# A change to a kernel

A Trainium2 kernel in Tile. Each change is traced through the code before it is run; then its result is given, and at the end why.

## The inputs

From the reference program:

~~~python
D_MODEL = 1024
BATCH = 1
SEQ = 256
DEPTH = 2
N_A_LAYERS = DEPTH // 2
N_B_LAYERS = DEPTH - N_A_LAYERS
EPS = 1e-6
D_RNN = D_MODEL
RG_HEADS = 4
RG_BLOCK = D_RNN // RG_HEADS
CONV_W = 4
RG_C = 8.0
HEAD_DIM = 128
N_HEADS = D_MODEL // HEAD_DIM
D_ATT = N_HEADS * HEAD_DIM
MOBA_BLOCK = 256
MOBA_TOPK = 3
Q_CHUNK = 16
NEG_INF = -1e30
kernel_name = 'hawk_moba_yoco_hybrid'
_drawn_inputs = setup_inputs
def setup_inputs(seed: int = 0) -> dict:
    key = jax.random.key(seed)
    ks = jax.random.split(key, 24)
    f32 = jnp.float32
    def nrm(k, shape, scale):
        return scale * jax.random.normal(k, shape, f32)
    a0 = jax.random.uniform(ks[12], (N_A_LAYERS, D_RNN), f32, 0.9, 0.999)
    s0 = a0 ** (1.0 / RG_C)
    return {
        'x': nrm(ks[0], (BATCH, SEQ, D_MODEL), 1.0),
        'c': nrm(ks[1], (BATCH, D_MODEL), 1.0),
        'mod_w': nrm(ks[2], (DEPTH, D_MODEL, 3 * D_MODEL), 0.5 * D_MODEL ** -0.5),
        'mod_b': nrm(ks[3], (DEPTH, 3 * D_MODEL), 0.02),
        'norm_g': 1.0 + nrm(ks[4], (DEPTH, D_MODEL), 0.02),
        'rg_w_in': nrm(ks[5], (N_A_LAYERS, D_MODEL, 2 * D_RNN), D_MODEL ** -0.5),
        'rg_conv_w': nrm(ks[6], (N_A_LAYERS, CONV_W, D_RNN), CONV_W ** -0.5),
        'rg_conv_b': nrm(ks[7], (N_A_LAYERS, D_RNN), 0.01),
        'rg_w_a': nrm(ks[8], (N_A_LAYERS, RG_HEADS, RG_BLOCK, RG_BLOCK), RG_BLOCK ** -0.5),
        'rg_b_a': nrm(ks[9], (N_A_LAYERS, D_RNN), 0.01),
        'rg_w_x': nrm(ks[10], (N_A_LAYERS, RG_HEADS, RG_BLOCK, RG_BLOCK), RG_BLOCK ** -0.5),
        'rg_b_x': nrm(ks[11], (N_A_LAYERS, D_RNN), 0.01),
        'rg_lambda': jnp.log(s0) - jnp.log1p(-s0),
        'rg_w_out': nrm(ks[13], (N_A_LAYERS, D_RNN, D_MODEL), D_RNN ** -0.5),
        'kv_norm_g': 1.0 + nrm(ks[14], (D_MODEL,), 0.02),
        'kv_mod_w': nrm(ks[15], (D_MODEL, 2 * D_MODEL), 0.5 * D_MODEL ** -0.5),
        'kv_mod_b': nrm(ks[16], (2 * D_MODEL,), 0.02),
        'w_kv': nrm(ks[17], (D_MODEL, 2 * D_ATT), D_MODEL ** -0.5),
        'att_w_in': nrm(ks[18], (N_B_LAYERS, D_MODEL, 2 * D_ATT), D_MODEL ** -0.5),
        'att_w_out': nrm(ks[19], (N_B_LAYERS, D_ATT, D_MODEL), D_ATT ** -0.5),
        'final_norm_g': 1.0 + nrm(ks[20], (D_MODEL,), 0.02),
    }
def setup_inputs(seed=0):
    import zlib
    import numpy as np
    out = dict(_drawn_inputs(seed))
    spreads = {}
    factors = {'norm_g': 8.0,
     'rg_conv_b': 7.406,
     'rg_b_a': 8.0,
     'rg_b_x': 8.0,
     'kv_norm_g': 8.0,
     'kv_mod_b': 8.0,
     'final_norm_g': 2.957}
    for name, (base, spread) in spreads.items():
        noise = np.random.default_rng([zlib.crc32(name.encode()), seed]).standard_normal(out[name].shape)
        drawn = base * np.exp(spread * noise) if base else spread * noise
        out[name] = jnp.asarray(drawn.astype(out[name].dtype))
    for name, factor in factors.items():
        out[name] = (out[name] * factor).astype(out[name].dtype)
    return out
~~~

## The kernel

This version passes the check below.

~~~python
import math
from contextlib import ExitStack
import concourse.bass as bass
import concourse.tile as tile
from concourse import mybir
from concourse.masks import make_identity
from concourse._compat import with_exitstack
F32 = mybir.dt.float32
F32R = mybir.dt.float32r
BF16 = mybir.dt.bfloat16
I32 = mybir.dt.int32
AF = mybir.ActivationFunctionType
ALU = mybir.AluOpType
AX = mybir.AxisListType
P = 128
D = 1024
KT = D // P
S = 256
ST = S // P
NH = 8
EPS = 1e-6
NEG = -1e30
NRAW = 11
NSPL = 3
NAHEAD = 2
NWARM = 30
MOD_ON_PE = {"m0", "mk", "g0"}
@with_exitstack
def kernel_body(ctx: ExitStack, tc: tile.TileContext, x, c, mod_w, mod_b, norm_g,
                       rg_w_in, rg_conv_w, rg_conv_b, rg_w_a, rg_b_a, rg_w_x, rg_b_x,
                       rg_lambda, rg_w_out, kv_norm_g, kv_mod_w, kv_mod_b, w_kv,
                       att_w_in, att_w_out, final_norm_g, out):
    nc = tc.nc
    V, A, PE, G = nc.vector, nc.scalar, nc.tensor, nc.gpsimd
    const = ctx.enter_context(tc.tile_pool(name="const", bufs=1))
    act = ctx.enter_context(tc.tile_pool(name="act", bufs=1))
    small = ctx.enter_context(tc.tile_pool(name="small", bufs=2))
    tmp = ctx.enter_context(tc.tile_pool(name="tmp", bufs=2))
    rawp = ctx.enter_context(tc.tile_pool(name="rawp", bufs=NRAW))
    splp = ctx.enter_context(tc.tile_pool(name="splp", bufs=NSPL))
    accp = ctx.enter_context(tc.tile_pool(name="accp", bufs=6, space=bass.MemoryType.PSUM))
    psp = ctx.enter_context(tc.tile_pool(name="psp", bufs=2, space=bass.MemoryType.PSUM))
    x, c, out = x[0], c[0], out[0]
    w_in, w_out = rg_w_in[0], rg_w_out[0]
    aw_in, aw_out = att_w_in[0], att_w_out[0]
    def rows(w, kt0, n):
        return w[kt0 * P:(kt0 + n) * P, :].rearrange("(k p) n -> p k n", p=P)
    def cols(w, c0, n):
        return w[:, c0:c0 + n].rearrange("(k p) n -> p k n", p=P)
    loads = []
    def want(name, shape, *src):
        loads.append((name, shape, src))
    def want_cols(nm, w, c0):
        for q in range(2):
            want(f"{nm}_{q}", [P, 4, 256], cols(w[q * 512:(q + 1) * 512], c0, 256))
    def want_rows(nm, w, k0=0, k1=KT):
        for k in range(k0, k1):
            want(f"{nm}_{k}", [P, D], w[k * P:(k + 1) * P, :])
    def want_pair(nm, w, i):
        want(f"{nm}_{i}", [P, 2, 512], rows(w, 2 * i, 2))
    for i in range(4):
        if i == 0:
            for k in range(2):
                want(f"m0h0_{k}", [P, KT, P], cols(mod_w[0], k * P, P))
                want(f"m0c0_{k}", [P, KT, P], cols(mod_w[0], D + k * P, P))
                want_rows("wu", w_in[:, 0:D], k, k + 1)
        else:
            want_cols(f"m0h{i}", mod_w[0], i * 256)
            want_cols(f"m0c{i}", mod_w[0], D + i * 256)
            want_rows("wu", w_in[:, 0:D], 2 * i, 2 * i + 2)
        want_pair("wga", w_in[:, D:D + 512], i)
    for j in range(2):
        want_cols(f"wg{2 + j}", w_in, D + (2 + j) * 256)
        for h in (2 * j, 2 * j + 1):
            want(f"wax{h}", [P, 4, 256], rg_w_a[0, h].rearrange("(k p) n -> p k n", p=P),
                 rg_w_x[0, h].rearrange("(k p) n -> p k n", p=P))
    want_rows("g0", mod_w[0][:, 2 * D:])
    for n in range(2):
        for q in range(4):
            want_pair(f"wo{n}", w_out[:, n * 512:(n + 1) * 512], q)
    for i in range(4):
        want_cols(f"mkh{i}", kv_mod_w, i * 256)
        want_cols(f"mkc{i}", kv_mod_w, D + i * 256)
        want_rows("wv", w_kv[:, D:], 2 * i, 2 * i + 2)
        want_pair("wka", w_kv[:, 0:512], i)
    for i in range(2, 4):
        want_cols(f"wk{i}", w_kv, i * 256)
    for i in range(4):
        want_cols(f"m1h{i}", mod_w[1], i * 256)
        want_cols(f"m1c{i}", mod_w[1], D + i * 256)
        want_rows("wgb", aw_in[:, D:], 2 * i, 2 * i + 2)
        want_pair("wqa", aw_in[:, 0:512], i)
    for i in range(2, 4):
        want_cols(f"wq{i}", aw_in, i * 256)
    want_rows("g1", mod_w[1][:, 2 * D:])
    for n in range(2):
        for q in range(4):
            want_pair(f"wo2{n}", aw_out[:, n * 512:(n + 1) * 512], q)
    index = {l[0]: i for i, l in enumerate(loads)}
    weights = [l[0] for l in loads if l[0][0] == "w"]
    windex = {n: i for i, n in enumerate(weights)}
    halves = {}
    got = {}
    def get(name):
        top = min(index[name] + NRAW, len(loads) - 1)
        while len(got) <= top:
            n, shape, src = loads[len(got)]
            t = rawp.tile(shape, F32, tag="raw", name=n)
            for i, sc in enumerate(src):
                nc.sync.dma_start(t if len(src) == 1 else t[:, 2 * i:2 * i + 2], sc)
            got[n] = t
        return got[name]
    def split_into(raw, hi, lo):
        A.copy(hi, raw)
        V.tensor_sub(lo, raw, hi.bitcast(F32))
    def wsplit(name):
        while len(halves) <= min(windex[name] + NAHEAD, len(weights) - 1):
            n = weights[len(halves)]
            t = get(n)
            shape = list(t.shape)
            hi = splp.tile(shape, F32R, tag="whi", name=n + "_hi")
            lo = splp.tile(shape, F32R, tag="wlo", name=n + "_lo")
            split_into(t, hi, lo)
            halves[n] = hi, lo
        return halves[name]
    def bank(name):
        return accp.tile([P, 512], F32, tag="acc", name=name)
    def pbank(name):
        return psp.tile([P, 512], F32, tag="ps", name=name)
    def mm3(o, ah, al, mh, ml, start, stop):
        PE.matmul(o, ah, mh, start=start, stop=False, skip_group_check=True)
        PE.matmul(o, ah, ml, start=False, stop=False, skip_group_check=True)
        PE.matmul(o, al, mh, start=False, stop=stop, skip_group_check=True)
    def gemm_T(banks, wh, wl, hh, hl, kt):
        for m in range(2 * len(banks)):
            gemm_m(banks, m, wh, wl, hh, hl, kt)
    def gemm_m(banks, m, wh, wl, hh, hl, kt):
        sl = slice(m * P, (m + 1) * P)
        mm3(banks[m // 2][:, (m % 2) * S:(m % 2 + 1) * S], wh[:, sl], wl[:, sl], hh[:, kt], hl[:, kt],
            kt == 0 and m % 2 == 0, kt == KT - 1)
    def proj_cols(name, hh, hl):
        b = bank("pj_" + name)
        for q in range(2):
            wh, wl = wsplit(f"{name}_{q}")
            for k in range(4):
                gemm_T([b], wh[:, k], wl[:, k], hh, hl, 4 * q + k)
        return b
    def pair_T(banks, name, hh, hl, i):
        wh, wl = wsplit(f"{name}_{i}")
        for k in range(2):
            gemm_T(banks, wh[:, k], wl[:, k], hh, hl, 2 * i + k)
    c8 = const.tile([KT, P], F32, name="c8")
    nc.sync.dma_start(c8, c.rearrange("(k p) -> k p", p=P))
    xr = act.tile([P, ST, D], F32, tag="xr", name="xr", bufs=2)
    for s in range(ST):
        nc.sync.dma_start(xr[:, s], x[s * P:(s + 1) * P, :])
    ones = const.tile([P, P], F32, name="ones")
    V.memset(ones, 1.0)
    ident = const.tile([P, P], F32, name="ident")
    make_identity(nc, ident)
    wm = pbank("warm")
    def warm(n):
        for _ in range(n):
            PE.matmul(wm[:, 0:P], ones, ones, start=True, stop=True)
    warm(7)
    maskf = const.tile([P, P], F32, name="maskf")
    G.memset(maskf, 0.0)
    G.affine_select(maskf, maskf, pattern=[[-1, P]], compare_op=ALU.is_ge, fill=NEG, base=0, channel_multiplier=1)
    pa = const.tile([64, P], F32, name="pa")
    pb = const.tile([88, P], F32, name="pb")
    G.dma_start(pa[0:48], mod_b.rearrange("l (k p) -> (l k) p", p=P))
    G.dma_start(pa[48:64], norm_g.rearrange("l (k p) -> (l k) p", p=P))
    G.dma_start(pb[0:32], rg_conv_w[0].rearrange("j (k p) -> (j k) p", p=P))
    for i, t in enumerate((rg_conv_b, rg_b_a, rg_b_x, rg_lambda)):
        G.dma_start(pb[32 + 8 * i:40 + 8 * i], t[0].rearrange("(k p) -> k p", p=P))
    G.dma_start(pb[64:72], kv_norm_g.rearrange("(k p) -> k p", p=P))
    G.dma_start(pb[72:88], kv_mod_b.rearrange("(k p) -> k p", p=P))
    sela = const.tile([P, 1], F32, name="sela")
    V.memset(sela, 0.0)
    selb = const.tile([P, 2, P], F32, name="selb")
    V.memset(selb, 0.0)
    for j in range(4):
        V.memset(sela[32 * j:32 * j + 1, :], 1.0)
        V.memset(selb[32 * j:32 * j + 1, j // 2], 1.0)
    pt = pbank("pt_c")
    PE.transpose(pt[:, 0:KT], c8, ident[0:KT, 0:KT])
    cT = const.tile([P, KT], F32, name="cT")
    V.tensor_copy(cT, pt[:, 0:KT])
    th = small.tile([P, KT], F32, name="cth")
    A.activation(th, cT, AF.Tanh, scale=0.5)
    V.scalar_tensor_tensor(th, th, 1.0, cT, ALU.add, ALU.mult)
    csT = const.tile([P, KT], F32, name="csT")
    V.tensor_scalar(csT, th, 0.5, None, ALU.mult)
    csB = const.tile([P, KT, 32], F32, name="csB")
    V.tensor_copy(csB, csT.unsqueeze(2).broadcast_to([P, KT, 32]))
    warm(NWARM)
    def rstd_of(ss, nm):
        n = ss.shape[-1]
        v = small.tile([P, n], F32, tag="rv", name="rv_" + nm)
        V.tensor_scalar(v, ss, 1.0 / D, EPS, ALU.mult, ALU.add)
        y = small.tile([P, n], F32, tag="ry", name="ry_" + nm)
        V.tensor_scalar(y.bitcast(I32), v.bitcast(I32), -0.5, float(0x5f3759df), ALU.mult, ALU.add)
        nv = small.tile([P, n], F32, tag="rn", name="rn_" + nm)
        V.tensor_scalar(nv, v, -0.5, None, ALU.mult)
        t = small.tile([P, n], F32, tag="rt", name="rt_" + nm)
        for _ in range(3):
            V.tensor_mul(t, y, y)
            V.tensor_mul(t, t, nv)
            V.scalar_tensor_tensor(y, t, 1.5, y, ALU.add, ALU.mult)
        return y
    def sumsq(row, ss, nm):
        sq = tmp.tile([P, D], F32, tag="xn", name="sq_" + nm, bufs=2)
        A.activation(sq, row, AF.Square, accum_out=ss)
    def norm_T(row, rstd, xnT, s, nm):
        xn = tmp.tile([P, D], F32, tag="xn", name="xn_" + nm, bufs=2)
        V.tensor_scalar(xn, row, rstd, None, ALU.mult)
        for q in range(2):
            ps = pbank(f"tp_{nm}{q}")
            for k in range(4):
                PE.transpose(ps[:, k * P:(k + 1) * P], xn[:, (4 * q + k) * P:(4 * q + k + 1) * P], ident)
            A.copy(xnT[:, 4 * q:4 * q + 4, s * P:(s + 1) * P], ps.rearrange("p (k n) -> p k n", n=P))
    def mod_part(nm, tag, parts):
        n = parts[0][0][0].shape[-1]
        part = tmp.tile([P, 2 * n], F32, tag="part", name=f"part{tag}")
        if nm in MOD_ON_PE:
            gv = pbank(f"gv{tag}")
            for w in range(2):
                for kt, (t, j) in enumerate(parts[w]):
                    q = kt % 4
                    PE.matmul(gv[32 * q:32 * q + 32, w * n:w * n + n], csB[:, kt, :], t[:, j, :],
                              start=(kt < 4), stop=(kt >= 4), tile_position=(0, 32 * q), skip_group_check=True)
            A.copy(part, gv[:, 0:2 * n])
            return part, sela
        for w in range(2):
            acc = part[:, w * n:w * n + n]
            for kt, (t, j) in enumerate(parts[w]):
                if kt == 0:
                    A.activation(acc, t[:, j], AF.Identity, scale=csT[:, 0:1])
                else:
                    V.scalar_tensor_tensor(acc, t[:, j], csT[:, kt:kt + 1], acc, ALU.mult, ALU.add)
        return part, ones[:, 0:1]
    def mod_h(nm, k0, n, parts, xnT, hi, lo, gain, bias1, bias):
        tag = f"{nm}{k0}"
        part, sv = mod_part(nm, tag, parts)
        cp = pbank(f"mc_{tag}")
        for k in range(2 * n):
            PE.matmul(cp[:, k:k + 1], part[:, k * P:(k + 1) * P], sv, start=True, stop=True, skip_group_check=True)
        sl = slice(k0, k0 + n)
        sh = small.tile([P, 2], F32, tag="sh", name=f"sh{tag}")
        gg = small.tile([P, 2], F32, tag="gg", name=f"gg{tag}")
        V.tensor_add(gg[:, 0:n], cp[:, n:2 * n], bias1[:, sl])
        V.tensor_mul(gg[:, 0:n], gg[:, 0:n], gain[:, sl])
        V.tensor_add(sh[:, 0:n], cp[:, 0:n], bias[:, sl])
        for k in range(n):
            hr = tmp.tile([P, S], F32, tag="hr", name=f"hr{tag}{k}", bufs=4)
            A.activation(hr, xnT[:, k0 + k], AF.Identity, bias=sh[:, k:k + 1], scale=gg[:, k:k + 1])
            split_into(hr, hi[:, k0 + k], lo[:, k0 + k])
    def mod_pair(nm, i, *args):
        parts = [[(get(f"{nm}{w}{i}_{r}"), j) for r in range(2) for j in range(4)] for w in "hc"]
        mod_h(nm, 2 * i, 2, parts, *args)
    def mod_one(nm, i, k, *args):
        parts = [[(get(f"{nm}{w}{i}_{k}"), j) for j in range(KT)] for w in "hc"]
        mod_h(nm, 2 * i + k, 1, parts, *args)
    def mod_gate(nm, src):
        gb = act.tile([P, D], F32, tag="gateB", name="gate_" + nm)
        row = const.tile([1, D], F32, tag="row", name="row_" + nm)
        G.dma_start(row, src)
        G.partition_broadcast(gb, row)
        if nm in MOD_ON_PE:
            gv = pbank("gv" + nm)
            for i in range(4):
                for k in range(2):
                    t = get(f"{nm}_{2 * i + k}")
                    for n in range(2):
                        j = 2 * n + k
                        PE.matmul(gv[32 * j:32 * j + 32, :], csB[:, 2 * i + k, :], t[:, n * 512:(n + 1) * 512],
                                  start=(i == 0), stop=(i == 3), tile_position=(0, 32 * j), skip_group_check=True)
            part = tmp.tile([P, 512], F32, tag="part", name="part" + nm)
            A.copy(part, gv)
            args = [(selb[:, n], part) for n in range(2)]
        else:
            acc = tmp.tile([P, D], F32, tag="rr", name="macc" + nm, bufs=1)
            for kt in range(KT):
                t = get(f"{nm}_{kt}")
                if kt == 0:
                    A.activation(acc, t, AF.Identity, scale=csT[:, 0:1])
                else:
                    V.scalar_tensor_tensor(acc, t, csT[:, kt:kt + 1], acc, ALU.mult, ALU.add)
            args = [(ones, acc[:, n * 512:(n + 1) * 512]) for n in range(2)]
        for n in range(2):
            ps = pbank(f"gt{nm}{n}")
            PE.matmul(ps, *args[n], start=True, stop=True)
            V.tensor_add(gb[:, n * 512:(n + 1) * 512], ps, gb[:, n * 512:(n + 1) * 512])
        return gb
    xnT = act.tile([P, KT, S], F32, tag="xnT", name="xnT0")
    ssx = small.tile([P, ST], F32, name="ssx")
    for s in range(ST):
        sumsq(xr[:, s], ssx[:, s:s + 1], f"a{s}")
    get("m0h0_0")
    rstd = rstd_of(ssx, "a")
    for s in range(ST):
        norm_T(xr[:, s], rstd[:, s:s + 1], xnT, s, f"a{s}")
        warm(3)
    pt = pbank("pt_a")
    PE.transpose(pt[:, 0:64], pa, ident[0:64, 0:64])
    paT = const.tile([P, 64], F32, name="paT")
    V.tensor_copy(paT, pt[:, 0:64])
    modbT = paT[:, 0:48].rearrange("p (l w k) -> p l w k", l=2, w=3)
    normT = paT[:, 48:64].rearrange("p (l k) -> p l k", l=2)
    b1T = const.tile([P, 2, KT], F32, name="b1T")
    V.tensor_scalar(b1T, modbT[:, :, 1, :], 1.0, None, ALU.add)
    h0_h = act.tile([P, KT, S], F32R, tag="hAh", name="h0_hi")
    h0_l = act.tile([P, KT, S], F32R, tag="hAl", name="h0_lo")
    ub = [bank(f"u{i}") for i in range(4)]
    gb = [bank(f"ga{i}") for i in range(2)]
    args0 = (xnT, h0_h, h0_l, normT[:, 0], b1T[:, 0], modbT[:, 0, 0])
    def u_rows(*kts):
        w = [wsplit(f"wu_{kt}") for kt in kts]
        for m in range(KT):
            for kt, (wh, wl) in zip(kts, w):
                gemm_m(ub, m, wh, wl, h0_h, h0_l, kt)
    mod_one("m0", 0, 0, *args0)
    mod_one("m0", 0, 1, *args0)
    u_rows(0)
    mod_pair("m0", 1, *args0)
    u_rows(1)
    pair_T(gb, "wga", h0_h, h0_l, 0)
    pt = pbank("pt_b")
    PE.transpose(pt[:, 0:88], pb, ident[0:88, 0:88])
    pbT = const.tile([P, 88], F32, name="pbT")
    V.tensor_copy(pbT, pt[:, 0:88])
    cwT = pbT[:, 0:32].rearrange("p (j k) -> p j k", j=4)
    cbT = pbT[:, 32:40]
    baT = pbT[:, 40:48]
    hbx = const.tile([P, KT], F32, name="hbx")
    V.tensor_scalar(hbx, pbT[:, 48:56], 0.5, None, ALU.mult)
    lamT = pbT[:, 56:64]
    kvnT = pbT[:, 64:72]
    kvbT = pbT[:, 72:88].rearrange("p (w k) -> p w k", w=2)
    kvb1T = const.tile([P, KT], F32, name="kvb1T")
    V.tensor_scalar(kvb1T, kvbT[:, 1], 1.0, None, ALU.add)
    nl = const.tile([P, KT], F32, name="nl")
    V.tensor_scalar(nl, lamT, -1.0, None, ALU.mult)
    na = const.tile([P, KT], F32, name="na")
    V.tensor_tensor(na, lamT, nl, ALU.min)
    ee = const.tile([P, KT], F32, name="ee")
    A.activation(ee, na, AF.Exp)
    uu = const.tile([P, KT], F32, name="uu")
    V.tensor_scalar(uu, ee, 1.0, None, ALU.add)
    ln = const.tile([P, KT], F32, name="ln")
    A.activation(ln, uu, AF.Ln)
    um = const.tile([P, KT], F32, name="um")
    V.tensor_scalar(um, uu, -1.0, None, ALU.add)
    V.tensor_sub(um, ee, um)
    ur = const.tile([P, KT], F32, name="ur")
    V.reciprocal(ur, uu)
    V.tensor_mul(um, um, ur)
    V.tensor_add(um, um, ln)
    sp = const.tile([P, KT], F32, name="sp")
    V.scalar_tensor_tensor(sp, nl, 0.0, um, ALU.max, ALU.add)
    p4 = const.tile([P, KT], F32, name="p4")
    n8 = const.tile([P, KT], F32, name="n8")
    V.tensor_scalar(p4, sp, 4.0, None, ALU.mult)
    V.tensor_scalar(n8, sp, -8.0, None, ALU.mult)
    for i in range(1, 4):
        if i < 3:
            mod_pair("m0", i + 1, *args0)
        if i < 3:
            u_rows(2 * i)
            u_rows(2 * i + 1)
        else:
            u_rows(6, 7)
        pair_T(gb, "wga", h0_h, h0_l, i)
    last = []
    def table(i):
        if last:
            tc.add_manual_dep(i.ins, last[0].ins.name, mybir.DependencyInfo(
                mybir.DependencyClass.NoSync, mybir.DependencyReason.DATA), reason="function tables")
        last[:] = [i]
    def silu2(b, sgt, i):
        tg = tmp.tile([P, 512], F32, tag="tg", name=f"tg_{b.name}")
        A.activation(tg, b, AF.Tanh, scale=0.5)
        V.scalar_tensor_tensor(sgt[:, 2 * i:2 * i + 2].rearrange("p k s -> p (k s)"), tg, 1.0, b, ALU.add, ALU.mult)
    sg = act.tile([P, KT, S], F32, tag="sg", name="sg0")
    uc = act.tile([P, KT, S], F32, tag="uc", name="uc")
    for i in range(2):
        silu2(gb[i], sg, i)
    def conv(m):
        u = ub[m // 2][:, (m % 2) * S:(m % 2 + 1) * S]
        A.activation(uc[:, m], u, AF.Identity, bias=cbT[:, m:m + 1], scale=cwT[:, 3, m:m + 1])
        for sft in range(1, 4):
            V.scalar_tensor_tensor(uc[:, m, sft:], u[:, 0:S - sft], cwT[:, 3 - sft, m:m + 1], uc[:, m, sft:],
                                   ALU.mult, ALU.add)
    for m in range(KT):
        conv(m)
    y_h = act.tile([P, KT, S], F32R, tag="yh", name="y0_hi")
    y_l = act.tile([P, KT, S], F32R, tag="yl", name="y0_lo")
    wg = act.tile([P, KT, S], F32, tag="xr", name="wgx", bufs=2)
    for j in range(2):
        silu2(proj_cols(f"wg{2 + j}", h0_h, h0_l), sg, 2 + j)
        aq = act.tile([P, 8, S], F32, tag=("vr", "kT")[j], name=f"aq{j}")
        ag, qg = aq[:, 0:4], aq[:, 4:8]
        rr = tmp.tile([P, 4, S], F32, tag="rr", name=f"rr{j}", bufs=1)
        js = slice(4 * j, 4 * j + 4)
        for h in range(2):
            d0 = 4 * j + 2 * h
            uh = tmp.tile([P, 2, S], F32R, tag="uh", name=f"uh{d0}")
            ul = tmp.tile([P, 2, S], F32R, tag="ul", name=f"ul{d0}")
            split_into(uc[:, d0:d0 + 2], uh, ul)
            wh, wl = wsplit(f"wax{2 * j + h}")
            pr = bank(f"pa{d0}")
            px = bank(f"px{d0}")
            for w, b in ((0, pr), (2, px)):
                for k in range(2):
                    for m in range(2):
                        sl = slice(m * P, (m + 1) * P)
                        mm3(b[:, m * S:(m + 1) * S], wh[:, w + k, sl], wl[:, w + k, sl], uh[:, k], ul[:, k],
                            k == 0 and m == 0, k == 1)
            tx = tmp.tile([P, 2, S], F32, tag="tg", name=f"tx{d0}")
            for m in range(2):
                dd = slice(d0 + m, d0 + m + 1)
                table(A.activation(rr[:, 2 * h + m], pr[:, m * S:(m + 1) * S], AF.Sigmoid, bias=baT[:, dd]))
            for m in range(2):
                dd = slice(d0 + m, d0 + m + 1)
                table(A.activation(tx[:, m], px[:, m * S:(m + 1) * S], AF.Tanh, bias=hbx[:, dd], scale=0.5))
            V.scalar_tensor_tensor(wg[:, d0:d0 + 2], tx, 1.0, uc[:, d0:d0 + 2], ALU.add, ALU.mult)
        for m in range(4):
            dd = slice(4 * j + m, 4 * j + m + 1)
            table(A.activation(ag[:, m], rr[:, m], AF.Exp, scale=n8[:, dd]))
            table(A.activation(rr[:, m], rr[:, m], AF.Tanh, scale=p4[:, dd]))
        table(A.activation(qg, rr, AF.Sqrt, scale=0.0625))
        V.scalar_tensor_tensor(wg[:, js], ag, 1.0, wg[:, js], ALU.add, ALU.mult)
        V.tensor_mul(wg[:, js], qg, wg[:, js])
        for m in range(4):
            V.tensor_tensor_scan(qg[:, m], ag[:, m], wg[:, 4 * j + m], 0.0, ALU.mult, ALU.add)
        for i in (2 * j, 2 * j + 1):
            sl = slice(2 * i, 2 * i + 2)
            V.tensor_mul(sg[:, sl], qg[:, 2 * i - 4 * j:2 * i - 4 * j + 2], sg[:, sl])
            split_into(sg[:, sl], y_h[:, sl], y_l[:, sl])
    def out_rows(name, hh, hl, done):
        for n in range(2):
            w = {}
            bs = [bank(f"r_{name}{n}{s}") for s in range(ST)]
            order = [(kt, s) for kt in range(KT) for s in range(ST)]
            if n == 1:
                order = [(kt, s) for kt in range(4) for s in range(ST)]
                order += [(kt, s) for s in range(ST) for kt in range(4, KT)]
            for kt, s in order:
                q = kt // 2
                if q not in w:
                    w[q] = wsplit(f"{name}{n}_{q}")
                wh, wl = w[q]
                sl = slice(s * P, (s + 1) * P)
                PE.matmul(bs[s], hh[:, kt, sl], wh[:, kt % 2], start=(kt == 0), stop=False)
                PE.matmul(bs[s], hh[:, kt, sl], wl[:, kt % 2], start=False, stop=False)
                PE.matmul(bs[s], hl[:, kt, sl], wh[:, kt % 2], start=False, stop=(kt == KT - 1))
                if kt == KT - 1:
                    done(n, s, bs[s])
    def resid(gate, src, dst):
        def f(n, s, b):
            sl = slice(n * 512, (n + 1) * 512)
            V.tensor_mul(dst[:, s, sl], b, gate[:, sl])
            V.tensor_add(dst[:, s, sl], dst[:, s, sl], src[:, s, sl])
        return f
    gate0 = mod_gate("g0", mod_b[0:1, 2 * D:3 * D])
    x1 = act.tile([P, ST, D], F32, tag="xr", name="x1", bufs=2)
    out_rows("wo", y_h, y_l, resid(gate0, xr, x1))
    x1T = act.tile([P, KT, S], F32, tag="xnT", name="x1T")
    for s in range(ST):
        ssx = small.tile([P, 1], F32, tag="ss", name=f"ss_b{s}")
        sumsq(x1[:, s], ssx, f"b{s}")
        norm_T(x1[:, s], rstd_of(ssx, f"b{s}"), x1T, s, f"b{s}")
    hk_h = act.tile([P, KT, S], F32R, tag="yh", name="hk_hi")
    hk_l = act.tile([P, KT, S], F32R, tag="yl", name="hk_lo")
    vr = act.tile([P, ST, D], F32, tag="vr", name="vr")
    kT = act.tile([P, NH, S], F32, tag="kT", name="kT")
    def modk(i):
        mod_pair("mk", i, x1T, hk_h, hk_l, kvnT, kvb1T, kvbT[:, 0])
    def copy2(dst, i, b):
        A.copy(dst[:, 2 * i:2 * i + 2].rearrange("p k s -> p (k s)"), b)
    vb = [[bank(f"v{s}{n}") for n in range(2)] for s in range(ST)]
    kb = [bank(f"k{i}") for i in range(2)]
    modk(0)
    for i in range(4):
        if i < 3:
            modk(i + 1)
        for kt in (2 * i, 2 * i + 1):
            wh, wl = wsplit(f"wv_{kt}")
            for s in range(ST):
                ss = slice(s * P, (s + 1) * P)
                for n in range(2):
                    ns = slice(n * 512, (n + 1) * 512)
                    mm3(vb[s][n], hk_h[:, kt, ss], hk_l[:, kt, ss], wh[:, ns], wl[:, ns], kt == 0, kt == KT - 1)
        pair_T(kb, "wka", hk_h, hk_l, i)
    for i in range(2):
        copy2(kT, i, kb[i])
    for s in range(ST):
        for n in range(2):
            A.copy(vr[:, s, n * 512:(n + 1) * 512], vb[s][n])
    for i in range(2, 4):
        copy2(kT, i, proj_cols(f"wk{i}", hk_h, hk_l))
    h1_h = act.tile([P, KT, S], F32R, tag="hAh", name="h1_hi")
    h1_l = act.tile([P, KT, S], F32R, tag="hAl", name="h1_lo")
    sg2 = act.tile([P, KT, S], F32, tag="sg", name="sg2")
    qT = act.tile([P, NH, S], F32, tag="uc", name="qT")
    def mod1(i):
        mod_pair("m1", i, x1T, h1_h, h1_l, normT[:, 1], b1T[:, 1], modbT[:, 1, 0])
    gb = [bank(f"g2{i}") for i in range(4)]
    qb = [bank(f"q{i}") for i in range(2)]
    mod1(0)
    for i in range(4):
        if i < 3:
            mod1(i + 1)
        for kt in (2 * i, 2 * i + 1):
            wh, wl = wsplit(f"wgb_{kt}")
            gemm_T(gb, wh, wl, h1_h, h1_l, kt)
        pair_T(qb, "wqa", h1_h, h1_l, i)
    for i in range(2):
        copy2(qT, i, qb[i])
    for i in range(4):
        silu2(gb[i], sg2, i)
    o_h = act.tile([P, KT, S], F32R, tag="yh", name="o_hi")
    o_l = act.tile([P, KT, S], F32R, tag="yl", name="o_lo")
    scale = 1.0 / math.sqrt(P)
    identb = const.tile([P, P], BF16, name="identb")
    V.tensor_copy(identb, ident)
    maskb = const.tile([P, P], BF16, name="maskb")
    V.tensor_copy(maskb, maskf)
    def attend(h):
        sc = pbank(f"sc{h}")
        PE.matmul(sc[:, 0:P], identb, maskb, start=True, stop=False, skip_group_check=True)
        PE.matmul(sc[:, 2 * P:3 * P], identb, maskb, start=False, stop=False, skip_group_check=True)
        PE.matmul(sc[:, 0:P], qT[:, h, 0:P], kT[:, h, 0:P], start=False, stop=False, skip_group_check=True)
        PE.matmul(sc[:, P:3 * P], qT[:, h, P:S], kT[:, h, :], start=False, stop=True, skip_group_check=True)
        mx = small.tile([P, 2], F32, tag="mx", name=f"mx{h}")
        V.reduce_max(mx[:, 0:1], sc[:, 0:P], axis=AX.X)
        V.reduce_max(mx[:, 1:2], sc[:, P:3 * P], axis=AX.X)
        V.tensor_scalar(mx, mx, -scale, None, ALU.mult)
        pr = tmp.tile([P, 3 * P], F32, tag="uh", name=f"prob{h}")
        sm = small.tile([P, 2], F32, tag="sm", name=f"sm{h}")
        A.activation(pr[:, 0:P], sc[:, 0:P], AF.Exp, bias=mx[:, 0:1], scale=scale, accum_out=sm[:, 0:1])
        A.activation(pr[:, P:], sc[:, P:3 * P], AF.Exp, bias=mx[:, 1:2], scale=scale, accum_out=sm[:, 1:2])
        V.reciprocal(sm, sm)
        A.activation(pr[:, 0:P], pr[:, 0:P], AF.Identity, scale=sm[:, 0:1])
        A.activation(pr[:, P:], pr[:, P:], AF.Identity, scale=sm[:, 1:2])
        pp = pbank(f"pp{h}")
        for t in range(3):
            PE.transpose(pp[:, t * P:(t + 1) * P], pr[:, t * P:(t + 1) * P], ident)
        pT = tmp.tile([P, 3 * P], F32, tag="ul", name=f"pT{h}")
        A.copy(pT, pp[:, 0:3 * P])
        oT = pbank(f"oT{h}")
        hs = slice(h * P, (h + 1) * P)
        PE.matmul(oT[:, 0:S], vr[:, 0, hs], pT[:, 0:S], start=True, stop=False, skip_group_check=True)
        PE.matmul(oT[:, P:S], vr[:, 1, hs], pT[:, S:], start=False, stop=True, skip_group_check=True)
        V.scalar_tensor_tensor(sg2[:, h], oT[:, 0:S], 0.5, sg2[:, h], ALU.mult, ALU.mult)
        split_into(sg2[:, h], o_h[:, h], o_l[:, h])
    for i in range(2):
        attend(2 * i)
        attend(2 * i + 1)
        copy2(qT, 2 + i, proj_cols(f"wq{2 + i}", h1_h, h1_l))
    for h in range(4, 8):
        attend(h)
    gate1 = mod_gate("g1", mod_b[1:2, 2 * D:3 * D])
    fgB = tmp.tile([P, D], F32, tag="a2", name="fgB", bufs=1)
    row = const.tile([1, D], F32, tag="row", name="row_f")
    G.dma_start(row, final_norm_g.rearrange("(o n) -> o n", o=1))
    G.partition_broadcast(fgB, row)
    x2 = act.tile([P, ST, D], F32, tag="xr", name="x2", bufs=2)
    r2 = resid(gate1, x1, x2)
    def fin(n, s, b):
        r2(n, s, b)
        if n == 1:
            ssx = small.tile([P, 1], F32, tag="ss", name=f"ss_f{s}")
            sumsq(x2[:, s], ssx, f"f{s}")
            rstd = rstd_of(ssx, f"f{s}")
            ot = tmp.tile([P, D], F32, tag="xn", name=f"ot{s}", bufs=2)
            V.scalar_tensor_tensor(ot, x2[:, s], rstd, fgB, ALU.mult, ALU.mult)
            nc.sync.dma_start(out[s * P:(s + 1) * P, :], ot)
    out_rows("wo2", o_h, o_l, fin)
_INS = ['x', 'c', 'mod_w', 'mod_b', 'norm_g', 'rg_w_in', 'rg_conv_w', 'rg_conv_b', 'rg_w_a',
        'rg_b_a', 'rg_w_x', 'rg_b_x', 'rg_lambda', 'rg_w_out', 'kv_norm_g', 'kv_mod_w',
        'kv_mod_b', 'w_kv', 'att_w_in', 'att_w_out', 'final_norm_g']
_OUTS = [((1, 256, 1024), 'float32')]
def kernel(**inputs):
    import numpy as _np
    import concourse.bacc as _bacc
    import concourse.tile as _tile
    from concourse import mybir as _mybir
    from concourse.bass_utils import run_bass_kernel_spmd as _run
    nc = _bacc.Bacc("TRN2", target_bir_lowering=False, num_devices=1)
    arrays, args = {}, []
    for name in _INS:
        a = _np.ascontiguousarray(inputs[name])
        arrays[f"in_{name}_dram"] = a
        args.append(nc.dram_tensor(f"in_{name}_dram", a.shape, _mybir.dt.from_np(a.dtype), kind="ExternalInput").ap())
    for i, (shape, dtype) in enumerate(_OUTS):
        dt = _mybir.dt.from_np(_np.dtype(dtype))
        args.append(nc.dram_tensor(f"out_{i}_dram", shape, dt, kind="ExternalOutput").ap())
    with _tile.TileContext(nc) as tc:
        kernel_body(tc, *args)
    r = _run(nc, [arrays], core_ids=[0])
    got = tuple(r.results[0][f"out_{i}_dram"] for i in range(len(_OUTS)))
    return got[0]
~~~

## The check

Each version is built for the chip and then run in the instruction-level simulator with its race detector on. The run must end, and the outputs must be finite and agree with the reference within bounds. A version can fail by a data race, a semaphore race, a deadlock, NaN or inf, wrong values, a read of memory that it has not written, or a refusal by the build. The simulator fills memory that was never written with NaN and refuses most reads of bytes that still belong to an earlier tile. Tile gives a tile its slot at its first write; tiles of one tag take their slots in the order in which the code first writes them, while other ready work may be reordered; a deadlock over slots is found when the kernel is built.

## Change 1, to the kernel above

~~~diff
--- before.py
+++ after.py
@@ -25,21 +25,225 @@
 NAHEAD = 2
 NWARM = 30
 MOD_ON_PE = {"m0", "mk", "g0"}
+class Plan:
+    SETS = {AF.Exp: "e", AF.Tanh: "es", AF.Sigmoid: "s", AF.Sqrt: "q", AF.Ln: "l"}
+    def __init__(self, nc, tc):
+        self.nc, self.tc = nc, tc
+        self.ops, self.slots, self.tiles = [], {}, {}
+    def engine(self, name):
+        return _Recorder(self, name, getattr(self.nc, name))
+    def pool(self, pool, bufs):
+        return _Pool(self, pool, bufs)
+    @staticmethod
+    def _region(ap):
+        t = ap.tensor
+        dims = ap.ap
+        step, p0 = dims[0][0], ap.start_partition()
+        lo = ap.offset - p0 * step if step else ap.offset
+        hi = lo + sum(abs(s) * (n - 1) for s, n in dims[1:]) + 1
+        if ap.space == bass.MemoryType.PSUM:
+            lo, hi, p0, p1 = 0, 1, 0, P
+        else:
+            p1 = p0 + dims[0][1]
+        return t.name, p0, p1, lo, hi
+    def record(self, eng, fn, args, kw, call):
+        outs = [kw.get("out", args[0] if args else None)]
+        if kw.get("accum_out") is not None:
+            outs.append(kw["accum_out"])
+        ins = [v for v in list(args) + list(kw.values()) if isinstance(v, bass.AP) and not any(v is o for o in outs)]
+        sb = lambda aps: [self._region(a) for a in aps if a.tensor.name in self.tiles]
+        self.ops.append(dict(i=len(self.ops), eng=eng, fn=fn, call=call, w=sb(outs), r=sb(ins),
+                             cost=self._cost(eng, fn, outs[0], ins, args, kw),
+                             sets=self.SETS.get(kw.get("func", args[2] if fn == "activation" else None), "")))
+    @staticmethod
+    def _free(ap):
+        return math.prod(ap.shape[1:])
+    def _cost(self, eng, fn, out, ins, args, kw):
+        psum = any(a.space == bass.MemoryType.PSUM for a in ins)
+        if fn == "dma_start":
+            return 50 if eng == "sync" else 1000
+        if eng == "tensor":
+            if fn == "transpose":
+                return 56
+            n = self._free(out)
+            if ins[-1].dtype != F32:
+                return max(25, n / 2.4 + 2.5)
+            return max(50, n / 0.6 + 5) / (4 if kw.get("tile_position") else 1)
+        n = self._free(ins[0]) if ins else self._free(out)
+        if eng == "scalar":
+            ptr = sum(isinstance(kw.get(k), bass.AP) for k in ("bias", "scale"))
+            return n / 1.2 + (52 if psum else 93) + 95 * ptr + (104 if "accum_out" in kw else 0)
+        if eng == "gpsimd":
+            return 100 + 2.1 * n
+        fast = not psum and fn in ("tensor_scalar", "tensor_copy", "memset")
+        return n / (1.92 if fast else 0.96) + 70 + (60 if psum else 0)
+    def _edges(self):
+        hist, users = {}, {}
+        for o in self.ops:
+            o["pre"] = pre = {}
+            for acc, reg in [(1, r) for r in o["w"]] + [(0, r) for r in o["r"]]:
+                name, p0, p1, lo, hi = reg
+                h = hist.setdefault(name, [])
+                for j, jw, jr in h:
+                    if (acc or jw) and j != o["i"] and jr[0] < p1 and p0 < jr[1] and jr[2] < hi and lo < jr[3]:
+                        pre[j] = 1
+                h.append((o["i"], acc, (p0, p1, lo, hi)))
+                users.setdefault(name, set()).add(o["i"])
+                if acc:
+                    h[:] = [e for e in h if e[0] == o["i"] or not (
+                        p0 <= e[2][0] and e[2][1] <= p1 and lo <= e[2][2] and e[2][3] <= hi)]
+        for s in self.slots.values():
+            for a, b in zip(s["names"], s["names"][s["bufs"]:]):
+                for v in users[b]:
+                    if not users[b] & self.ops[v]["pre"].keys():
+                        self.ops[v]["pre"].update(dict.fromkeys(users[a], 1))
+    LAT = 150
+    def _lat(self, a, b):
+        if a["fn"] == "dma_start":
+            return 2100 + 1456
+        if a["eng"] == b["eng"]:
+            return 0 if a["eng"] in ("tensor", "sync") else 60
+        return self.LAT
+    def order(self):
+        self._edges()
+        ops = self.ops
+        n = len(ops)
+        succ = [[] for _ in ops]
+        for o in ops:
+            for j in o["pre"]:
+                succ[j].append(o["i"])
+        prev = {}
+        for o in ops:
+            if o["eng"] in ("sync", "gpsimd", "tensor"):
+                j = prev.get(o["eng"])
+                if j is not None and j not in o["pre"]:
+                    succ[j].append(o["i"])
+                    if o["eng"] != "tensor":
+                        o["pre"][j] = 0
+                prev[o["eng"]] = o["i"]
+        tail = [0.0] * n
+        deg = [0] * n
+        for i in range(n):
+            for j in succ[i]:
+                deg[j] += 1
+        topo = [i for i in range(n) if not deg[i]]
+        for i in topo:
+            for j in succ[i]:
+                deg[j] -= 1
+                if not deg[j]:
+                    topo.append(j)
+        assert len(topo) == n, [(ops[i]["fn"], ops[i]["w"]) for i in range(n) if deg[i]][:20]
+        for i in reversed(topo):
+            o = ops[i]
+            t = 0
+            for j in succ[i]:
+                real = i in ops[j]["pre"] and ops[j]["pre"][i]
+                if o["fn"] == "dma_start" and not real:
+                    gap = 1456
+                else:
+                    gap = o["cost"] + (self._lat(o, ops[j]) if real else 0)
+                t = max(t, tail[j] + gap)
+            tail[i] = t if succ[i] else o["cost"]
+        left = [len(o["pre"]) for o in ops]
+        free = {e: 0.0 for e in ("tensor", "vector", "scalar", "gpsimd", "sync")}
+        ready = {e: [] for e in free}
+        at = [0.0] * n
+        start, fin = [None] * n, [0.0] * n
+        queue, cur = 0.0, "e"
+        for o in ops:
+            if not left[o["i"]]:
+                ready[o["eng"]].append(o["i"])
+        done = 0
+        while done < n:
+            best = None
+            for e, rs in ready.items():
+                if not rs:
+                    continue
+                ests = [(max(free[e], at[i]), i) for i in rs]
+                t0 = min(t for t, _ in ests)
+                if e == "tensor":
+                    i = min(i for t, i in ests if t <= t0 + self.WAIT)
+                elif e in ("sync", "gpsimd"):
+                    i = min(i for _, i in ests)
+                else:
+                    def key(ti):
+                        t, i = ti
+                        k = tail[i] - (t - t0)
+                        if e == "scalar" and ops[i]["sets"] and cur not in ops[i]["sets"]:
+                            k -= self.SWITCH
+                        return -k, i
+                    i = min((x for x in ests if x[0] <= t0 + self.WAIT), key=key)[1]
+                t = max(free[e], at[i])
+                if best is None or t < best[0]:
+                    best = t, e, i
+            t, e, i = best
+            o = ops[i]
+            ready[e].remove(i)
+            if o["sets"] and cur not in o["sets"]:
+                cur = o["sets"][0]
+                free[e] = max(free[e], t) + 1280
+                t = free[e]
+            start[i] = t
+            fin[i] = t + o["cost"]
+            free[e] = fin[i]
+            if o["fn"] == "dma_start" and e == "sync":
+                queue = max(queue, t + 1100) + 1456
+                fin[i] = queue
+                free[e] = t + 450
+            done += 1
+            for j in succ[i]:
+                if i in ops[j]["pre"]:
+                    if ops[j]["pre"][i]:
+                        lat = 1000 if o["fn"] == "dma_start" else self._lat(o, ops[j])
+                        at[j] = max(at[j], fin[i] + lat)
+                    else:
+                        at[j] = max(at[j], start[i])
+                    left[j] -= 1
+                    if not left[j]:
+                        ready[ops[j]["eng"]].append(j)
+        self.span = max(fin)
+        return sorted(range(n), key=lambda i: (start[i], i))
+    WAIT, SWITCH = 300, 4000
+    def issue(self):
+        with self.tc.manual_schedule():
+            for i in self.order():
+                self.ops[i]["call"]()
+class _Recorder:
+    def __init__(self, plan, name, eng):
+        self.plan, self.name, self.eng = plan, name, eng
+    def __getattr__(self, fn):
+        f = getattr(self.eng, fn)
+        def call(*args, **kw):
+            self.plan.record(self.name, fn, args, kw, lambda: f(*args, **kw))
+        return call
+class _Pool:
+    def __init__(self, plan, pool, bufs):
+        self.plan, self.p, self.bufs = plan, pool, bufs
+    def tile(self, shape, dtype, name, tag=None, bufs=None):
+        bufs = bufs or self.bufs
+        t = self.p.tile(shape, dtype, name=name, tag=tag or name, bufs=bufs)
+        key = (id(self.p), tag or name)
+        s = self.plan.slots.setdefault(key, dict(bufs=bufs, names=[]))
+        assert s["bufs"] == bufs, (tag, name)
+        self.plan.tiles[t.tensor.name] = (key, len(s["names"]))
+        s["names"].append(t.tensor.name)
+        return t
 @with_exitstack
 def kernel_body(ctx: ExitStack, tc: tile.TileContext, x, c, mod_w, mod_b, norm_g,
                        rg_w_in, rg_conv_w, rg_conv_b, rg_w_a, rg_b_a, rg_w_x, rg_b_x,
                        rg_lambda, rg_w_out, kv_norm_g, kv_mod_w, kv_mod_b, w_kv,
                        att_w_in, att_w_out, final_norm_g, out):
     nc = tc.nc
-    V, A, PE, G = nc.vector, nc.scalar, nc.tensor, nc.gpsimd
-    const = ctx.enter_context(tc.tile_pool(name="const", bufs=1))
-    act = ctx.enter_context(tc.tile_pool(name="act", bufs=1))
-    small = ctx.enter_context(tc.tile_pool(name="small", bufs=2))
-    tmp = ctx.enter_context(tc.tile_pool(name="tmp", bufs=2))
-    rawp = ctx.enter_context(tc.tile_pool(name="rawp", bufs=NRAW))
-    splp = ctx.enter_context(tc.tile_pool(name="splp", bufs=NSPL))
-    accp = ctx.enter_context(tc.tile_pool(name="accp", bufs=6, space=bass.MemoryType.PSUM))
-    psp = ctx.enter_context(tc.tile_pool(name="psp", bufs=2, space=bass.MemoryType.PSUM))
+    plan = Plan(nc, tc)
+    V, A, PE, G, SP = (plan.engine(e) for e in ("vector", "scalar", "tensor", "gpsimd", "sync"))
+    const = plan.pool(ctx.enter_context(tc.tile_pool(name="const", bufs=1)), 1)
+    act = plan.pool(ctx.enter_context(tc.tile_pool(name="act", bufs=1)), 1)
+    small = plan.pool(ctx.enter_context(tc.tile_pool(name="small", bufs=2)), 2)
+    tmp = plan.pool(ctx.enter_context(tc.tile_pool(name="tmp", bufs=2)), 2)
+    rawp = plan.pool(ctx.enter_context(tc.tile_pool(name="rawp", bufs=NRAW)), NRAW)
+    splp = plan.pool(ctx.enter_context(tc.tile_pool(name="splp", bufs=NSPL)), NSPL)
+    accp = plan.pool(ctx.enter_context(tc.tile_pool(name="accp", bufs=6, space=bass.MemoryType.PSUM)), 6)
+    psp = plan.pool(ctx.enter_context(tc.tile_pool(name="psp", bufs=2, space=bass.MemoryType.PSUM)), 2)
     x, c, out = x[0], c[0], out[0]
     w_in, w_out = rg_w_in[0], rg_w_out[0]
     aw_in, aw_out = att_w_in[0], att_w_out[0]
@@ -105,9 +309,9 @@
         top = min(index[name] + NRAW, len(loads) - 1)
         while len(got) <= top:
             n, shape, src = loads[len(got)]
-            t = rawp.tile(shape, F32, tag="raw", name=n)
+            t = rawp.tile(shape, F32, tag="raw", name=n, bufs=NRAW)
             for i, sc in enumerate(src):
-                nc.sync.dma_start(t if len(src) == 1 else t[:, 2 * i:2 * i + 2], sc)
+                SP.dma_start(t if len(src) == 1 else t[:, 2 * i:2 * i + 2], sc)
             got[n] = t
         return got[name]
     def split_into(raw, hi, lo):
@@ -118,15 +322,15 @@
             n = weights[len(halves)]
             t = get(n)
             shape = list(t.shape)
-            hi = splp.tile(shape, F32R, tag="whi", name=n + "_hi")
-            lo = splp.tile(shape, F32R, tag="wlo", name=n + "_lo")
+            hi = splp.tile(shape, F32R, tag="whi", name=n + "_hi", bufs=NSPL)
+            lo = splp.tile(shape, F32R, tag="wlo", name=n + "_lo", bufs=NSPL)
             split_into(t, hi, lo)
             halves[n] = hi, lo
         return halves[name]
     def bank(name):
-        return accp.tile([P, 512], F32, tag="acc", name=name)
+        return accp.tile([P, 512], F32, tag="acc", name=name, bufs=6)
     def pbank(name):
-        return psp.tile([P, 512], F32, tag="ps", name=name)
+        return psp.tile([P, 512], F32, tag="ps", name=name, bufs=2)
     def mm3(o, ah, al, mh, ml, start, stop):
         PE.matmul(o, ah, mh, start=start, stop=False, skip_group_check=True)
         PE.matmul(o, ah, ml, start=False, stop=False, skip_group_check=True)
@@ -150,16 +354,18 @@
         for k in range(2):
             gemm_T(banks, wh[:, k], wl[:, k], hh, hl, 2 * i + k)
     c8 = const.tile([KT, P], F32, name="c8")
-    nc.sync.dma_start(c8, c.rearrange("(k p) -> k p", p=P))
+    SP.dma_start(c8, c.rearrange("(k p) -> k p", p=P))
+    wg = act.tile([P, KT, S], F32, tag="xr", name="wgx", bufs=2)
     xr = act.tile([P, ST, D], F32, tag="xr", name="xr", bufs=2)
     for s in range(ST):
-        nc.sync.dma_start(xr[:, s], x[s * P:(s + 1) * P, :])
+        SP.dma_start(xr[:, s], x[s * P:(s + 1) * P, :])
     ones = const.tile([P, P], F32, name="ones")
     V.memset(ones, 1.0)
     ident = const.tile([P, P], F32, name="ident")
-    make_identity(nc, ident)
-    wm = pbank("warm")
+    G.memset(ident, 0.0)
+    G.affine_select(ident, ident, pattern=[[-1, P]], compare_op=ALU.not_equal, fill=1.0, base=0, channel_multiplier=1)
     def warm(n):
+        wm = pbank("warm")
         for _ in range(n):
             PE.matmul(wm[:, 0:P], ones, ones, start=True, stop=True)
     warm(7)
@@ -371,12 +577,6 @@
         else:
             u_rows(6, 7)
         pair_T(gb, "wga", h0_h, h0_l, i)
-    last = []
-    def table(i):
-        if last:
-            tc.add_manual_dep(i.ins, last[0].ins.name, mybir.DependencyInfo(
-                mybir.DependencyClass.NoSync, mybir.DependencyReason.DATA), reason="function tables")
-        last[:] = [i]
     def silu2(b, sgt, i):
         tg = tmp.tile([P, 512], F32, tag="tg", name=f"tg_{b.name}")
         A.activation(tg, b, AF.Tanh, scale=0.5)
@@ -395,7 +595,6 @@
         conv(m)
     y_h = act.tile([P, KT, S], F32R, tag="yh", name="y0_hi")
     y_l = act.tile([P, KT, S], F32R, tag="yl", name="y0_lo")
-    wg = act.tile([P, KT, S], F32, tag="xr", name="wgx", bufs=2)
     for j in range(2):
         silu2(proj_cols(f"wg{2 + j}", h0_h, h0_l), sg, 2 + j)
         aq = act.tile([P, 8, S], F32, tag=("vr", "kT")[j], name=f"aq{j}")
@@ -419,16 +618,16 @@
             tx = tmp.tile([P, 2, S], F32, tag="tg", name=f"tx{d0}")
             for m in range(2):
                 dd = slice(d0 + m, d0 + m + 1)
-                table(A.activation(rr[:, 2 * h + m], pr[:, m * S:(m + 1) * S], AF.Sigmoid, bias=baT[:, dd]))
+                A.activation(rr[:, 2 * h + m], pr[:, m * S:(m + 1) * S], AF.Sigmoid, bias=baT[:, dd])
             for m in range(2):
                 dd = slice(d0 + m, d0 + m + 1)
-                table(A.activation(tx[:, m], px[:, m * S:(m + 1) * S], AF.Tanh, bias=hbx[:, dd], scale=0.5))
+                A.activation(tx[:, m], px[:, m * S:(m + 1) * S], AF.Tanh, bias=hbx[:, dd], scale=0.5)
             V.scalar_tensor_tensor(wg[:, d0:d0 + 2], tx, 1.0, uc[:, d0:d0 + 2], ALU.add, ALU.mult)
         for m in range(4):
             dd = slice(4 * j + m, 4 * j + m + 1)
-            table(A.activation(ag[:, m], rr[:, m], AF.Exp, scale=n8[:, dd]))
-            table(A.activation(rr[:, m], rr[:, m], AF.Tanh, scale=p4[:, dd]))
-        table(A.activation(qg, rr, AF.Sqrt, scale=0.0625))
+            A.activation(ag[:, m], rr[:, m], AF.Exp, scale=n8[:, dd])
+            A.activation(rr[:, m], rr[:, m], AF.Tanh, scale=p4[:, dd])
+        A.activation(qg, rr, AF.Sqrt, scale=0.0625)
         V.scalar_tensor_tensor(wg[:, js], ag, 1.0, wg[:, js], ALU.add, ALU.mult)
         V.tensor_mul(wg[:, js], qg, wg[:, js])
         for m in range(4):
@@ -575,8 +774,9 @@
             rstd = rstd_of(ssx, f"f{s}")
             ot = tmp.tile([P, D], F32, tag="xn", name=f"ot{s}", bufs=2)
             V.scalar_tensor_tensor(ot, x2[:, s], rstd, fgB, ALU.mult, ALU.mult)
-            nc.sync.dma_start(out[s * P:(s + 1) * P, :], ot)
+            SP.dma_start(out[s * P:(s + 1) * P, :], ot)
     out_rows("wo2", o_h, o_l, fin)
+    plan.issue()
 _INS = ['x', 'c', 'mod_w', 'mod_b', 'norm_g', 'rg_w_in', 'rg_conv_w', 'rg_conv_b', 'rg_w_a',
         'rg_b_a', 'rg_w_x', 'rg_b_x', 'rg_lambda', 'rg_w_out', 'kv_norm_g', 'kv_mod_w',
         'kv_mod_b', 'w_kv', 'att_w_in', 'att_w_out', 'final_norm_g']
~~~

### Trace

1. Hunks in order.
- `Plan`, `_Recorder`, `_Pool` are added. Instructions are recorded, given edges, ordered by a host-side model, and replayed in `with self.tc.manual_schedule()`.
- V, A, PE, G and a new SP become recorders; all eight pools are wrapped with their bufs.
- `rawp`, `splp`, `accp`, `psp` calls get explicit bufs 11, 3, 6, 2, as before. Loads and stores go through SP.
- `wg` (tag "xr", bufs 2) moves ahead of `xr`.
- `make_identity` becomes `G.memset` plus `affine_select`. `warm` takes a new "ps" bank per call.
- `table` and its manual dependencies go. `plan.issue()` is added last.

2. Identity. `G.affine_select(ident, ident, pattern=[[-1, P]], compare_op=ALU.not_equal, fill=1.0, base=0, channel_multiplier=1)` evaluates p - j. Where it is nonzero the 0.0 is kept; at p = j, 1.0 is filled. `ident` is in SBUF, legal for GpSimd. The read of `ident` is dropped because `v is o`, but the call is still a write over the memset's region, so an edge from the memset exists. Identity is correct.

3. Is any instruction left outside the recorder and so issued before its producers? The `nc.sync` calls for `c8`, `xr`, the raw loads and the output are all SP now, and `make_identity` and `tc.add_manual_dep`, which used the builder directly, are gone. Every remaining instruction uses a recorder. `lambda: f(*args, **kw)` sits inside `call`, so each recording binds its own arguments. No early issue.

4. Are data edges complete? `record` takes `out` as `args[0]`, adds `accum_out`, and takes every other AP, keywords included, as a read. Thus `bias=sh[:, k:k + 1]`, `scale=csT[:, 0:1]` and `sm` from `accum_out` count. An edge is made when `(acc or jw)` and the hulls overlap. History is pruned only for entries contained in a new write; those overlap it, so it is already ordered after them, and later accesses meet the new write. Strided writes such as `xnT[:, 4*q:4*q+4, s*P:(s+1)*P]` have larger hulls, which adds edges rather than losing any.

5. Tensor order. The tensor chain enters `succ` but not `pre`, so the replay may reorder matmuls. Can an accumulation break? For PSUM `_region` sets `lo, hi, p0, p1 = 0, 1, 0, P`: every write of a tile conflicts with every other access of it. The first matmul of `u0`, with start at kt 0 and m 0, stays ahead of m 1, which has start False and shares that bank; likewise the mask matmul in `sc`. The Trainium skill's PSUM page says a first-flag clears the bank's bits over the written quadrants, so order within a bank is what matters, and it is kept. Two live tiles never share a bank.

6. Slot edges: `zip(s["names"], s["names"][s["bufs"]:])` is a fixed rotation by `tile()` call. Tag "xr" now lists wgx, xr, x1, x2. The pairs are (wgx, x1) and (xr, x2). Had `xr` stayed first, the pair (xr, x1) would make `V.tensor_mul(dst...)` wait for the add reading both `xr` and `x1`, a cycle. With the move, x1 waits for wgx's users, finished before `y_h`, and x2 waits for the x1 residual's reads of xr. The real first write of xr still precedes wgx's, and two slots hold both.

7. Other rotations for cycles.
- "acc": u0..u3, ga0, ga1 fill six; pj_wg2 waits u0, pa0 u1, px0 u2, pa2 u3, px2 ga0, pj_wg3 ga1. These are read by `conv` and `silu2` on earlier data. Middle: v00 waits pa6, k1 waits r_wo11. Last: r_wo211 waits q1, read by `copy2`. All point backwards.
- "ps": per head sc, pp, oT; oT waits sc's users, pp of the next head waits oT. Backwards.
- "whi": wu_0, wu_1, wga_0, then wu_2 waits wu_0's matmuls. `u_rows(6, 7)` and the last half of `out_rows` hold two of three.
- "raw": load 11 (wu_2) waits users of load 0; mod_pair 2 needs loads 14–17, which wait users of 3–6. Load 6, wga_0, is only split, into the third pair. mod_pair 3 needs 21–24, waiting on 10–13; 13 is wga_1, whose split waits wga_0's matmuls, which precede it. No cycle.
- "row", "rr", "gateB" with one buffer: row_g0, row_g1, row_f and gate0, gate1 follow the chained GpSimd order.

8. Does the replay keep slots available? Each rotation column has one live tile at a time, since first writes depend on all users of the previous one. So at most bufs tiles live at any point of the issue order, and Tile finds a free slot. Sorting by `(start, i)` respects edges because every cost is positive and `left` counts them all. A slot deadlock does not arise from the printed order.

9. Name collisions. `pbank("warm")` is called four times. If `t.tensor.name` repeated, `users` would merge: "warm" sits at positions 0 and 2, and its first matmul would depend on itself, stopping at `assert len(topo) == n`. Whether Tile makes tensor names unique is not printed; nor is how `bitcast` names its tensor, nor that a whole tile counts as `bass.AP`. Other names are distinct (`pa` against `pa0`). These stay open and are not evidence of a fault.

10. Removed `table` dependencies fixed only the activation order, NoSync and for speed. Data edges from `rr` to Exp, Tanh, and Sqrt remain: the Tanh that overwrites `rr[:, m]` follows Exp's read by a write-after-read edge. That the skill's table sets are loaded before each use belongs to the compiler. `wg` is still first written by the `V.scalar_tensor_tensor` of d0, ahead of its reads. Nothing here loses a wait, since Tile derives semaphores from the replayed accesses.

11. Weighing. No data race, wrong value or cycle follows from the printed lines. The riskiest new access is x1's first write under rotation while `xr` is still read, closed by moving `wg = act.tile(... tag="xr" ...)` ahead of `xr`. The remaining risk is in builder behaviour: repeated "warm" names and `manual_schedule`, which would show as a refusal at build. The forecast is a pass.

Verdict before the run: it passes the check (chance of passing: 79 in 100).

### Result

The version passed the check.

## Why change 1 passed

A near version read memory that it had not written, or went out of bounds:

~~~text
RuntimeError: Attempt to read data for sbuf tensor y0_lo_244 (id: 144) accessed memory that's uninitialized
~~~

From that version to this one:

~~~diff
--- before.py
+++ after.py
@@ -116,10 +116,9 @@
         for o in ops:
             if o["eng"] in ("sync", "gpsimd", "tensor"):
-                if o["eng"] in prev:
-                    succ[prev[o["eng"]]].append(o["i"])
+                j = prev.get(o["eng"])
+                if j is not None and j not in o["pre"]:
+                    succ[j].append(o["i"])
                     if o["eng"] != "tensor":
-                        o["pre"].setdefault(prev[o["eng"]], 0)
-                    else:
-                        o["chain"] = prev["tensor"]
+                        o["pre"][j] = 0
                 prev[o["eng"]] = o["i"]
         tail = [0.0] * n
~~~

The replay is safe only if an operation becomes ready after its last predecessor. `left` starts at `len(o["pre"])`, and pops run `for j in succ[i]`, doing `left[j] -= 1` whenever `i in ops[j]["pre"]`. So each operation must stand exactly once in the `succ` list of each of its predecessors. `_edges` fills `pre` as a dict, giving one entry each; the engine chain then adds more. The line that keeps this right is `if j is not None and j not in o["pre"]:`.

The near version appended to `succ[prev[o["eng"]]]` without that test. Consecutive matmuls into one bank already have a data edge, because `_region` makes all accesses of a PSUM tile overlap and both matmuls are writes. The later one then stood twice in the earlier one's `succ`, two came off its `left`, and it became ready with one predecessor still outstanding. In `out_rows`, the matmul with `hl[:, kt, sl]` follows two into the same bank and also needs the `V.tensor_sub` that writes `y_l`. Replayed before it, Tile sees a read with no write, which fits `y0_lo_244 ... uninitialized`. The message names the tensor, not the reader, but in the code only that `V.tensor_sub` writes `y_l` and only that matmul reads it. Here the duplicate is gone, and `start` order respects every edge in `pre`. The deciding rule comes from the code: one decrement per counted predecessor. The message supports it.

On a chip. No chip run of this version is shown, and a pass in the simulator leaves that open.

The trace in hindsight. Steps 4, 6 and 8 carried the pass. Step 8 touches the deciding place with "`left` counts them all", a true statement, but it never counted how often one predecessor's `succ` holds the same operation, which is where the near version broke; step 11 named the `xr`/`x1` rotation as riskiest instead. The doubts in step 9 close for the simulator: the replay ran, and `y0_lo_244` suggests that tensor names carry a distinguishing suffix, so four "warm" banks did not merge. `manual_schedule` was accepted by the build. Those rested on builder behaviour that is not printed.

To carry over. When a change adds a hand-written list scheduler with predecessor counts, check that each operation appears exactly once in the successor list of each counted predecessor, especially where a program-order chain is added over existing data edges.
